# A change to a kernel

A Trainium2 kernel in raw Bass. Each change is traced through the code before it is run; then its result is given, and at the end why.

## The inputs

From the reference program:

~~~python
D_MODEL = 1024
BATCH = 1
SEQ = 256
DEPTH = 2
F32 = jnp.float32
CHUNK = 64
N_EVEN = (DEPTH + 1) // 2
N_ODD = DEPTH // 2
NORM_EPS = 1e-6
A_Q_HEADS = 8
A_KV_HEADS = 2
A_GROUP = A_Q_HEADS // A_KV_HEADS
A_HEAD_DIM = D_MODEL // 16
A_WINDOW = 128
A_WINDOW_CHUNKS = A_WINDOW // CHUNK
B_HEADS = 4
B_DK = D_MODEL // 8
B_DV = D_MODEL // 8
C_HEADS = 8
C_DK = D_MODEL // 16
C_DV = D_MODEL // 16
C_CONV = 4
D_HEADS = 4
D_DK = D_MODEL // 16
D_DV = D_MODEL // 8
ROPE_BASE = 10000.0
MOE_GROUPS = 4
MOE_EXPERTS_PER_GROUP = 8
MOE_TOP_K = 2
MOE_HIDDEN = D_MODEL // 8
EVEN_SPLITS = (A_Q_HEADS * A_HEAD_DIM, A_KV_HEADS * A_HEAD_DIM, A_KV_HEADS * A_HEAD_DIM,
               B_HEADS * B_DK, B_HEADS * B_DK, B_HEADS * B_DV, B_HEADS * B_DV)
EVEN_IN = sum(EVEN_SPLITS)
EVEN_MIX = A_Q_HEADS * A_HEAD_DIM + B_HEADS * B_DV
C_QKV = C_HEADS * (2 * C_DK + C_DV)
ODD_IN = sum(ODD_SPLITS)
ODD_MIX = C_HEADS * C_DV + D_HEADS * D_DV
~~~

The reference program's inputs, by name, type and shape:

~~~text
x: float32 [1, 256, 1024]
mix_norm: float32 [2, 1024]
moe_norm: float32 [2, 1024]
ev_w_in: float32 [1, 1024, 2816]
ev_w_out: float32 [1, 1024, 1024]
a_q_gain: float32 [1, 64]
a_k_gain: float32 [1, 64]
a_sinks: float32 [1, 8]
b_lb_logits: float32 [3, 512]
b_out_gain: float32 [1, 128]
od_w_in: float32 [1, 1024, 3600]
od_w_out: float32 [1, 1024, 1024]
c_conv_w: float32 [1, 4, 1536]
c_a_log: float32 [1, 8]
c_dt_bias: float32 [1, 8]
c_out_gain: float32 [1, 64]
d_out_gain: float32 [1, 4, 128]
d_out_bias: float32 [1, 4, 128]
moe_w_rg: float32 [2, 1024, 4]
moe_b_rg: float32 [2, 4]
moe_w_re: float32 [2, 1024, 32]
moe_b_re: float32 [2, 32]
moe_w_gate: float32 [2, 4, 8, 1024, 128]
moe_w_up: float32 [2, 4, 8, 1024, 128]
moe_w_down: float32 [2, 4, 8, 128, 1024]
~~~

## The kernel

This version passes the check below. Parts that the changes do not touch are left out, as marked.

~~~python
from contextlib import ExitStack
import numpy as np
import concourse.bass as bass
from concourse import mybir
F32 = mybir.dt.float32
F32R = mybir.dt.float32r
U8 = mybir.dt.uint8
ALU = mybir.AluOpType
ACT = mybir.ActivationFunctionType
AX = mybir.AxisListType.X
P = 128
T = 256
NT = T // P
D = 1024
KT = D // P
CH = 64
# ... lines 17 to 19 left out
G, E = 4, 8
SLOTS = 4
SLOT = 3 * D
UNITS = 6
UNIT = D
C_ID, C_TRIU, C_SLOW, C_STRIU, C_ONES, C_NEG, C_IOTA = (i * P for i in range(7))
# ... lines 26 to 36 left out
QUADS = 8
# ... lines 38 to 40 left out
NTD_SLOT = 1
# ... lines 42 to 84 left out
LOGITS = (4, 6)
def program(nc, x, mix_norm, moe_norm, ev_w_in, ev_w_out, a_q_gain, a_k_gain, a_sinks, b_lb_logits,
# ... lines 87 to 90 left out
    with ctx:
# ... lines 92 to 108 left out
        X = sb("X", [P, NT, D])
        CT = sb("CT", [P, C_END])
        MK = sb("MK", [P, len(LEVELS), P], U8)
        MKC = sb("MKC", [P, 6, CH], U8)
# ... lines 113 to 126 left out
        RB = BC[:, 88:160].rearrange("p (l n) -> p l n", l=2)
        ident = CT[:, C_ID:C_ID + P]
# ... lines 129 to 142 left out
        HTL = m.take("HTL", [P, KT, T], F32R)
# ... lines 144 to 174 left out
        SL = m.take("SL", [P, 12, T])
# ... lines 176 to 185 left out
        XC = at("XC", [P, 2, 8, 64], ht + 4096)
        QC = at("QC", [P, 2, 8, 64], ht + 12288)
        YC = at("YC", [P, 8, NT, 64], gb)
        NTD = at("NTD", [P, 8, 384], base + NTD_SLOT * SLOT * 4)
# ... lines 190 to 211 left out
        SIL = m.take("SIL", [P, 2, P])
        HID = m.take("HID", [P, 2, P])
# ... lines 214 to 217 left out
        PS = ctx.enter_context(nc.psum_tensor("PS", [P, 8, 512], F32))
        sems = {}
        cnt = {}
        def sem(name):
            if name not in sems:
                sems[name] = ctx.enter_context(nc.semaphore(name))
            return sems[name]
        def done(ins, name, n=1):
            ins.then_inc(sem(name), n)
            cnt[name] = cnt.get(name, 0) + n
            return cnt[name]
        def linker(eng, name):
            def link(ins, also=None):
                if also is not None:
                    eng.wait_ge(sem(also), done(ins, also))
                else:
                    eng.wait_ge(sem(name), done(ins, name))
# ... lines 235 to 262 left out
        NORM_BANK = (0, 1, 2, 3, 6, 7, 1, 2)
# ... lines 264 to 464 left out
        def split_hi(act, i, j):
# ... lines 466 to 476 left out
            done(nc.scalar.activation(hi, raw, ACT.Copy, scale=1.0 if gain is None else gain), "unit_hi")
# ... lines 478 to 493 left out
        def product(ps, ah, al, bh, bl, start, stop):
            nc.tensor.matmul(ps, ah, bh, start=start, stop=False)
            nc.tensor.matmul(ps, ah, bl, start=False, stop=False)
            return nc.tensor.matmul(ps, al, bh, start=False, stop=stop)
# ... lines 498 to 538 left out
        MOV, MOF, MSL, MGS, MOG, MRS, MGR = mw(32), mw(2), mw(40), mw(10), mw(64), mw(10), mw(80)
# ... lines 540 to 548 left out
        MSQ, GC = sm(4), sm(2 * KT)
        NH, MS, MSE, RS, MSC = sm(64), sm(2), sm(2), sm(2), sm(6)
# ... lines 551 to 557 left out
        def rsqrt(pool, link, name, out, ss, tmp, scale, n=1, rows=slice(0, P)):
# ... lines 559 to 567 left out
        def _(pool):
# ... lines 569 to 609 left out
            for c in range(2):
                rows = slice(CH * c, CH * c + CH)
                link(nc.gpsimd.tensor_copy(MKC[rows, :, :], MKF[rows, 0:6, rows]), also="mask")
            link(nc.gpsimd.memset(RST[:, :], 1.0))
            done(nc.gpsimd.memset(RST[:, :].rearrange("p (c t) -> p c t", t=CH)[:, :, 0:1], 0.0), "b_rst")
# ... lines 615 to 621 left out
            for L in range(2, 9):
# ... lines 623 to 636 left out
                elif L == 7:
                    v, dv = (a.rearrange("p (n c) -> p n c", c=P) for a in (bf, d))
                    done(nc.gpsimd.tensor_copy(dv[:, :, CH:], v[:, :, CH:]), "b_d")
                    done(nc.gpsimd.tensor_tensor(out=dv[:, :, 0:CH], in0=v[:, :, CH - 1:CH].to_broadcast([P, 8, CH]),
                                                 in1=v[:, :, 0:CH], op=ALU.subtract), "b_d")
                else:
                    v, dv = LB[:, :, :], d.rearrange("p (h t) -> p h t", h=4)
                    sh = [P, 4, CH]
# ... lines 645 to 668 left out
            for c in range(2):
                rows = slice(CH * c, CH * c + CH)
                pool.wait_ge(sem("hT_ps"), 20)
                link(nc.gpsimd.tensor_copy(YC[rows, :, :, :].rearrange("p h i t -> p (h i) t"),
                                           bc(ident[rows, rows], 1, [CH, 16, CH])), also="c_yi")
# ... lines 674 to 695 left out
            for i in range(NT):
                link(nc.gpsimd.memset(UT[CH:P, 2 * i, :, 0:CH], 0.0), also="c_uz")
# ... lines 698 to 700 left out
            for g in range(2):
                hs = slice(4 * g, 4 * g + 4)
                pool.wait_ge(sem(f"c_Y{g}"), 5)
                link(nc.gpsimd.tensor_copy(UT[CH:P, 0::2, hs, CH:P], YC[CH:P, hs, :, :].rearrange("p h i t -> p i h t")), also="c_ys")
# ... lines 705 to 712 left out
        def _(act):
# ... lines 714 to 726 left out
            def norm_hi(layer, kb):
                for k in (2 * kb, 2 * kb + 1):
                    act.wait_ge(sem("hT_ps"), 12 * layer + k + 1)
                    done(nc.scalar.activation(HTH[:, k, :], PS[:, NORM_BANK[k], 0:T], ACT.Copy,
                                              scale=GC[:, KT * layer + k:KT * layer + k + 1]), "hT_hi")
            def lhs_hi(n, pieces):
                for at, kb, bank in pieces:
                    act.wait_ge(sem("hT_ps"), 12 * (n // 2) + 8 + at + 1)
                    done(nc.scalar.activation(HTH[:, 2 * kb:2 * kb + 2, :], PS[:, bank, :].rearrange("p (k t) -> p k t", k=2),
                                              ACT.Copy), "hT_hi")
            def evacuate(layer, c):
                kind, c0, w = CHUNKS[layer][c]
                o = outs_before[layer, "in", c]
                for n in range(NT if kind == "tok" else w // P):
                    chunk_done(act, layer, "in", c)
                    ps = PS[:, bank_of(layer, "in", c, n), :]
                    if kind == "tok":
                        dst = (TM[:, n, c0 - 1536:c0 - 1536 + w] if layer else
                               TA[:, n, c0:c0 + w] if c0 < 768 else TB[:, n, c0 - 1792:c0 - 1792 + w])
                        done(nc.scalar.activation(dst, ps[:, 0:w], ACT.Copy), "proj_ev")
                    elif layer:
                        act.wait_ge(sem("c_pad"), 1)
                        done(nc.scalar.activation(CB[:, 3 * c + n, 3:3 + T], ps[:, 0:T], ACT.Copy), "proj_ev")
                    else:
                        blk = (c0 - 768) // P + n
                        if blk < 4:
                            nc.scalar.activation(TQ[:, blk, :], ps[:, 0:T], ACT.Tanh, scale=0.5)
                            done(nc.scalar.activation(QR[:, blk, :], ps[:, 0:T], ACT.Copy), "proj_ev")
                        else:
                            done(nc.scalar.activation(TF[:, blk - 4, :], ps[:, 0:T], ACT.Tanh, scale=0.5), "proj_ev")
# ... lines 757 to 776 left out
            def router_input(l):
                def transposed(b):
                    act.wait_ge(sem("m_T"), 4 * l + b + 1)
                    done(nc.scalar.activation(HTF[:, 2 * b:2 * b + 2, :],
                                              PS[:, ROUTER_T[l] + b % 2, :].rearrange("p (k t) -> p k t", k=2),
                                              ACT.Copy), "m_ht")
# ... lines 783 to 788 left out
                def gather_hi(c):
                    _, c0, w = OUT_CHUNKS[c]
                    done(nc.scalar.activation(HH[:, :, :].rearrange("p i (k q) -> p i k q", k=KT)[:, :, :, c0 // KT:(c0 + w) // KT],
                                              X[:, :, c0:c0 + w].rearrange("p i (q k) -> p i k q", k=KT), ACT.Copy), "m_hh")
# ... lines 793 to 802 left out
            def moe(l):
# ... lines 804 to 806 left out
                def gathered(g):
                    w = T if g < G else SPILL
                    for u in range(5):
# ... lines 810 to 812 left out
                        if u < 4:
                            nc.scalar.activation(GT[:, g % 2, 2 * u, 0:w], src[:, 0:w], ACT.Copy,
                                                 scale=GP[:, l, 2 * u:2 * u + 1])
                            done(nc.scalar.activation(GT[:, g % 2, 2 * u + 1, 0:w], src[:, T:T + w], ACT.Copy,
                                                      scale=GP[:, l, 2 * u + 1:2 * u + 2]), "g_ev")
                        else:
                            dst = PTR[:, 2 * g:2 * g + 2, :].rearrange("p q t -> p (q t)") if g < G else PTRS[:, :]
                            done(nc.scalar.activation(dst, src[:, 0:2 * w], ACT.Copy), "g_ev")
# ... lines 821 to 828 left out
                def hidden_T(t):
                    act.wait_ge(sem("hid_T"), PARTS * l + t + 1)
                    o = P * (t % 2)
                    done(nc.scalar.activation(HIDT[:, t % 2, :], PS[:, 1, o:o + P], ACT.Copy), "hid_c")
                def y_hi(t):
                    act.wait_ge(sem("comb"), 4 * (PARTS * l + t))
                    for b in range(2):
                        act.wait_ge(sem("dn"), downs(l, ORDER[t]) - (1 - b) * (4 if ORDER[t] < QUADS else 1))
                        done(nc.scalar.activation(YH[:, 512 * b:512 * b + 512], PS[:, 2 + b, :], ACT.Copy), "y_hi")
# ... lines 838 to 847 left out
            def overflow(l):
                act.wait_ge(sem("m_ovi"), l + 1)
                over = act.value_load(OVI[0:1, l, 0:1], min_val=0, max_val=1)
                with act.If(over > 0):
                    with act.Fori(0, G * E) as e:
                        act.wait_ge(sem(f"ov{l}_pe"), 3 * e + 1)
                        for i in range(NT):
                            ins = nc.scalar.activation(SIL[:, i, :], PS[:, 0, T * i:T * i + P], ACT.Silu, scale=RS[:, i:i + 1])
                        done(ins, f"ov{l}_act")
                        act.wait_ge(sem(f"ov{l}_pe"), 3 * e + 2)
                        done(nc.scalar.activation(HIDT[:, :, :], PS[:, 1, 0:T].rearrange("p (i n) -> p i n", i=2), ACT.Copy),
# ... lines 859 to 861 left out
            def layer0_early(c):
                if c == 2:
                    act.wait_ge(sem("pt_ps"), 2)
                    done(nc.scalar.activation(PT[:, 0:80], PS[:, 7, 0:80], ACT.Copy), "pt")
# ... lines 866 to 869 left out
            act.wait_ge(sem("pt"), done(nc.scalar.activation(GC, PS[:, 7, 0:2 * KT], ACT.Copy), "pt"))
# ... lines 871 to 894 left out
            def q_rows(n):
                act.wait_ge(sem("a_T"), n + 1)
                done(nc.scalar.activation(QT[:, 2 * n:2 * n + 2, :], PS[:, 4 + n, :].rearrange("p (a t) -> p a t", a=2),
                                          ACT.Copy, scale=PT[:, 60:61]), "a_QT")
            def k_rows():
                act.wait_ge(sem("a_T"), 3)
                done(nc.scalar.activation(KTT[:, :, :], PS[:, 4, :].rearrange("p (a t) -> p a t", a=2), ACT.Copy,
                                          scale=PT[:, 61:62]), "a_QT")
            def swapped_values():
                act.wait_ge(sem("proj_ev"), outs_before[0, "in", 5])
                done(nc.scalar.activation(VS[0:64, :], TA[0:64, 1, 640:768], ACT.Copy), "a_vs")
                done(nc.scalar.activation(VS[64:128, :], TA[64:128, 0, 640:768], ACT.Copy), "a_vs")
# ... lines 907 to 914 left out
            def probs_T(i):
                act.wait_ge(sem("a_PT"), 2 * i + 2)
                b = (4, 2)[i]
                done(nc.scalar.activation(PTS[:, i, :, :], PS[:, b:b + 2, :].rearrange("p a (h t) -> p (a h) t", t=P), ACT.Copy),
                     "a_PTS")
            def own_state():
                act.wait_ge(sem("b_cp"), 7)
                act.wait_ge(sem("b_mm"), 8)
                done(nc.scalar.activation(AT[0:64, :, :, CH:].rearrange("p i h t -> p (i h) t"),
                                          PS[0:64, 7, :].rearrange("p (n t) -> p n t", n=8), ACT.Copy), "b_off")
            def first_state():
                act.wait_ge(sem("b_mm"), 9)
                done(nc.scalar.activation(AXB[:, :, :], PS[:, 6, :].rearrange("p (h t) -> p h t", h=4), ACT.Copy), "b_off")
# ... lines 928 to 977 left out
            out_splits(4)
            lhs_hi(1, A_PIECES)
            squares(0)
            squares(1)
            output_gate()
            out_splits(5, 6, 7)
            lhs_hi(1, B_PIECES)
            out_splits(8, 9, 10, 11)
            router_input(0)
            if stop == 1:
                return
            moe(0)
            if stop == 2:
                return
            first_split(1)
            norm(2)
            def conv_tanh(c):
                act.wait_ge(sem("c_conv"), 3 * c + 3)
                done(nc.scalar.activation(CB[:, 3 * c:3 * c + 3, 0:T], SL[:, 3 * c:3 * c + 3, :], ACT.Tanh, scale=0.5), "c_tanh")
            def layer1_early(c):
                if 2 <= c < 6:
                    conv_tanh(c - 2)
                if c == 6:
                    act.wait_ge(sem("c_xa"), 3)
                    link(nc.scalar.activation(XE, XB_, ACT.Exp, scale=-1.0))
                    done(nc.scalar.activation(EA, ALOG, ACT.Exp), "c_sp")
                    done(nc.scalar.activation(XE, XE, ACT.Ln, bias=1.0), "c_sp")
                    act.wait_ge(sem("c_silu"), 3)
                    done(nc.scalar.activation(SQC[:, :, :], SL[:, 0:8, :], ACT.Square), "c_sqc")
                if c == 7:
                    act.wait_ge(sem("sumsq"), 4)
                    done(nc.scalar.activation(LNK.rearrange("p (i n) -> p i n", i=2),
                                              CSS.rearrange("p (i n) -> p i n", i=2)[:, :, 8:16], ACT.Ln), "c_lnk")
                if c == 9:
                    act.wait_ge(sem("c_ga"), 5)
                    done(nc.scalar.activation(GA[:, :, :], GA[:, :, :], ACT.Exp), "c_gexp")
            def layer1_middle(c, j):
                if (c, j) == (8, 1):
                    for b in range(2):
                        act.wait_ge(sem("d_T"), b + 1)
                        done(nc.scalar.activation(QTD[:, 2 * b:2 * b + 2, :], PS[:, 6 + b, :].rearrange("p (a t) -> p a t", a=2),
                                                  ACT.Copy), "d_QT")
            in_projection(1, len(CHUNKS[1]), layer1_early, layer1_middle)
            evacuate(1, len(CHUNKS[1]) - 1)
# ... lines 1022 to 1035 stand in the diff
                if L == 6:
                    ins = nc.scalar.activation(to[CH:P], ps[CH:P], ACT.Copy)
                else:
                    h = 2 ** L
                    both = to.rearrange("p (q a c) -> p q a c", a=2, c=h)
                    src = ps[:, 0:256].rearrange("p (q c) -> p q c", c=h)
                    if L == 1:
                        ins = nc.scalar.activation(both, bc(src, 2, [P, 256 // h, 2, h]), ACT.Copy)
                    else:
                        ins = nc.scalar.activation(both[:, :, 0, :], src, ACT.Copy)
                done(ins, f"c_Qs{g}")
            def solved(i, g, n):
                act.wait_ge(sem("c_U"), n)
                o = 256 * i
                done(nc.scalar.activation(U[:, i, 4 * g:4 * g + 4, :],
                                          PS[:, 2 * i + g, o:o + 256].rearrange("p (h n) -> p h n", h=4), ACT.Copy), "c_Us")
# ... lines 1052 to 1066 stand in the diff
                    for g in range(2):
                        hs = slice(4 * g, 4 * g + 4)
                        act.wait_ge(sem(f"c_Y{g}"), 5)
                        done(nc.scalar.activation(UT[0:CH, 0::2, hs, 0:CH], YC[0:CH, hs, :, :].rearrange("p h i t -> p i h t"),
                                                  ACT.Copy), "c_ul")
                if L == 2:
                    act.wait_ge(sem("d_xc"), 1)
                    done(nc.scalar.activation(SQD[:, :, :], QRD[:, :, :, :].rearrange("p i h n -> p i (h n)"), ACT.Square), "d_sq")
            act.wait_ge(sem("d_mix"), 1)
            act.wait_ge(sem("d_O"), 2)
            out_split(1, 0)
            solved(0, 0, 1)
            solved(0, 1, 2)
            lhs_hi(3, D_PIECES)
            out_split(1, 1)
            squares(0, 0, 1)
            solved(1, 0, 3)
            squares(1, 0, 2)
            out_split(1, 2)
            solved(1, 1, 4)
            squares(0, 1, 3)
            out_split(1, 3)
            squares(1, 1, 4)
            lhs_hi(3, C_PIECES[0:1])
            out_split(1, 4)
            out_split(1, 5)
            lhs_hi(3, C_PIECES[1:2])
            for n in range(6, 12):
                out_split(1, n)
            router_input(1)
            if stop == 3:
                return
            moe(1)
        @block.vector
        def _(dve):
            link = linker(dve, "dve_step")
            def tt(out, a, b, op):
                return nc.vector.tensor_tensor(out=out, in0=a, in1=b, op=op)
            def ts(out, a, s1, op0, s2=None, op1=None):
                if op1 is None:
                    return nc.vector.tensor_scalar(out=out, in0=a, scalar1=s1, scalar2=None, op0=op0)
                return nc.vector.tensor_scalar(out=out, in0=a, scalar1=s1, scalar2=s2, op0=op0, op1=op1)
            def stt(out, a, s, b, op0, op1):
                return nc.vector.scalar_tensor_tensor(out=out, in0=a, scalar=s, in1=b, op0=op0, op1=op1)
            def total(out, a, op=ALU.add):
                return nc.vector.tensor_reduce(out=out, in_=a, axis=AX, op=op)
            MUL, ADD, SUB = ALU.mult, ALU.add, ALU.subtract
            def norm(n):
                if n == 0:
                    dve.wait_ge(sem("gain_in"), 32)
                for i in range(NT):
                    dve.wait_ge(sem("rs"), n + i + 1)
                    done(ts(DGR[:, i, :], ident, RS[:, i:i + 1], MUL), "dg")
            def norm_lo(layer, kb):
                for k in (2 * kb, 2 * kb + 1):
                    dve.wait_ge(sem("hT_hi"), 12 * layer + k + 1)
                    ins = stt(HTL[:, k, :], PS[:, NORM_BANK[k], 0:T], GC[:, KT * layer + k:KT * layer + k + 1],
                              HTH[:, k, :].bitcast(F32), MUL, SUB)
                done(ins, "hT_lo")
# ... lines 1126 to 1143 left out
            def out_add(layer, c):
                _, c0, w = OUT_CHUNKS[c]
                for n in range(NT):
                    chunk_done(dve, layer, "out", c)
                    ins = tt(X[:, n, c0:c0 + w], PS[:, bank_of(layer, "out", c, n), 0:w], X[:, n, c0:c0 + w], ADD)
                    done(ins, "proj_ev")
# ... lines 1150 to 1161 left out
            def moe(l):
                def ranks(vals, n, k, low, most, out):
# ... lines 1164 to 1167 left out
                    link(stt(fb, fa, 0.0, bc(CT[:, low:low + k * k], 1, [P, n, k * k]), ALU.is_equal, MUL))
# ... lines 1169 to 1179 left out
                for i in range(NT):
                    ins = stt(lg[:, i, :], PS[:, LOGITS[l] + i, 0:G + G * E], RS[:, i:i + 1], RB[:, l, :], MUL, ADD)
                link(ins)
# ... lines 1183 to 1239 left out
                def gate_slots(g):
                    dve.wait_ge(sem("m_gg"), (G + 1) * l + NTH[g] + 1)
                    if g < G:
                        ps = PS[:, 1, 256 + 10 * g:266 + 10 * g].rearrange("p (q j) -> p q j", q=2)
                        blk = MSL[:, 0:8].rearrange("p (q j) -> p q j", q=2)
                        nc.vector.tensor_copy(MRS[:, 2 * g:2 * g + 2].unsqueeze(2), ps[:, :, 4:5])
                        link(tt(blk, ps[:, :, 0:4], bc(CT[:, C_BLK:C_BLK + 4], 1, [P, 2, 4]), MUL))
                        done(total(MGS[:, 2 * g:2 * g + 2], blk), "m_gs")
                    else:
                        ps = PS[:, 1, 300:340].rearrange("p (q j) -> p q j", q=QUADS)
                        nc.vector.tensor_copy(MRS[:, QUADS:PARTS], ps[:, 0, 4:5])
                        link(tt(MSL[:, 0:32].rearrange("p (q j) -> p q j", q=QUADS), ps[:, :, 0:4],
# ... lines 1252 to 1282 left out
            def overflow(l):
                dve.wait_ge(sem("m_ovi"), l + 1)
                over = dve.value_load(OVI[0:1, l, 0:1], min_val=0, max_val=1)
                with dve.If(over > 0):
# ... lines 1287 to 1295 left out
                    with dve.Fori(0, G * E) as e:
# ... lines 1297 to 1301 left out
                        for i in range(NT):
                            ins = stt(HID[:, i, :], SIL[:, i, :], MOG[:, G * E * i:G * E * (i + 1)][:, bass.ds(e, 1)],
                                      PS[:, 0, T * i + P:T * i + T], MUL, MUL)
                        done(ins, f"ov{l}_dve")
                        dve.wait_ge(sem(f"ov{l}_pe"), 3 * e + 3)
                        for i in range(NT):
                            for b in range(2):
                                xs = X[:, i, 512 * b:512 * b + 512]
                                ins = tt(xs, PS[:, 2 + 2 * i + b, :], xs, ADD)
                        done(ins, f"ov{l}_dve")
# ... lines 1312 to 1360 left out
            def diagonal():
                dve.wait_ge(sem("b_mm"), 1)
                done(tt(at8, PS[:, 4:6, :].rearrange("p i (h t) -> p (i h) t", h=4), bc(ident, 1, [P, 8, P]), MUL), "b_cp")
# ... lines 1364 to 1480 left out
            def conv(c):
                dve.wait_ge(sem("proj_ev"), outs_before[1, "in", c] + 3)
                for tap in range(4):
                    for b in range(3 * c, 3 * c + 3):
                        w = PT[:, tap * 12 + b:tap * 12 + b + 1]
                        src = CB[:, b, tap:tap + T]
                        if tap == 0:
                            ins = ts(SL[:, b, :], src, w, MUL)
                        else:
                            ins = stt(SL[:, b, :], src, w, SL[:, b, :], MUL, ADD)
                        if tap == 3:
                            done(ins, "c_conv")
                        elif b == 3 * c + 2:
                            link(ins)
# ... lines 1495 to 1503 left out
            def layer1_small(c):
# ... lines 1505 to 1516 left out
                    dve.wait_ge(sem("c_st"), 1)
                    done(ts(CSS, PS[:, 7, 0:32], 4 * EPS, ADD), "sumsq")
                    dve.wait_ge(sem("sumsq"), 4)
                    link(ts(EPSR.rearrange("p (i n) -> p i n", i=2), CSS.rearrange("p (i n) -> p i n", i=2)[:, :, 0:8],
                            256 * EPS, MUL))
                    dve.wait_ge(sem("c_lnk"), 1)
                    link(tt(SPL.rearrange("p (i h) -> p i h", i=2), XE.rearrange("p (i m h) -> p i m h", i=2, m=2)[:, :, 1, :],
                            LNK.rearrange("p (i h) -> p i h", i=2), ADD))
                    dve.wait_ge(sem("c_b"), 1)
                    link(tt(BCOL[:, 0:16], PS[:, 6, 0:16], SPL, ADD), also="c_rb")
                    link(tt(BCOL[:, 16:24], PS[:, 6, 16:24], SPL[:, 0:8], SUB), also="c_rb")
                if c == 8:
                    dve.wait_ge(sem("c_row"), 1)
                    rows = [PS[:, 4 + 2 * i:6 + 2 * i, :].rearrange("p a (h t) -> p (a h) t", t=P) for i in range(2)]
                    tri = [GA[:, :, 0:P], GA[:, :, 2 * P:3 * P]]
                    for i in range(NT):
                        link(tt(tri[i], rows[i], bc(BCOL[:, 8 * i:8 * i + 8], 2, [P, 8, P]), SUB), also="c_ga")
                    done(tt(GA[:, :, P:2 * P], rows[1], bc(BCOL[:, 16:24], 2, [P, 8, P]), ADD), "c_ga")
                    for i in range(NT):
                        done(tt(tri[i], tri[i], bc(CT[:, C_NEG:C_NEG + P], 1, [P, 8, P]), ADD), "c_ga")
            in_projection(1, len(CHUNKS[1]), lambda c: (layer1_early(c), layer1_small(c)))
            def negated(g):
                dve.wait_ge(sem("c_kk"), g + 1)
                if g:
                    done(stt(NTD[:, 6:8, :], PS[:, 2:4, 0:384], -1.0, GA[:, 6:8, :], MUL, MUL), "c_nt")
                    done(stt(NTD[:, 4:6, :], PS[:, 4:6, 0:384], -1.0, GA[:, 4:6, :], MUL, MUL), "c_nt")
                else:
                    done(stt(NTD[:, 0:4, :], PS[:, 4:8, 0:384], -1.0, GA[:, 0:4, :], MUL, MUL), "c_nt")
                dve.wait_ge(sem("c_nt"), 2 * g + 1)
                hs = slice(4 * g, 4 * g + 4)
                for c in range(2):
                    rows = slice(CH * c, CH * c + CH)
                    src = NTD[rows, hs, :].rearrange("p h (a t) -> p h a t", t=CH)[:, :, c::4, :]
                    done(nc.vector.copy_predicated(YC[rows, hs, :, :],
                                                   MKC[rows, 0, :].unsqueeze(1).unsqueeze(1).to_broadcast([CH, 4, 2, CH]), src), "c_ones")
            def inverse_level(g, L):
                dve.wait_ge(sem(f"c_Z{g}"), L)
                hs = slice(4 * g, 4 * g + 4)
                if L < 6:
                    c = 2 ** (L + 1)
                    sh = [P, 8, CH // c, c // 2]
                    to = YC[:, hs, :, :].rearrange("p h i (m c) -> p (h i) m c", c=c)[:, :, :, c // 2:]
                    m1 = MKC[:, L, :].rearrange("p (m c) -> p m c", c=c)[:, :, c // 2:]
                    z = PS[:, 4 + g, 0:256].rearrange("p (n m c) -> p n m c", n=8, c=c // 2)
                    done(nc.vector.copy_predicated(to, m1.unsqueeze(1).to_broadcast(sh), z), f"c_Y{g}")
# ... lines 1562 to 1567 stand in the diff
                hs = slice(2 * r, 2 * r + 2)
                done(tt(ATD[:, hs, 0:T], PS[:, 6:8, 0:T], dec[:, hs, :], MUL), "d_at")
                done(tt(ATD[:, hs, T:384], PS[:, 6:8, T:384], dec[:, hs, 0:P], MUL), "d_at")
            def query_scores(r):
                dve.wait_ge(sem("c_qkp"), r + 1)
                hs = slice(2 * r, 2 * r + 2)
                done(tt(GA[:, hs, :], PS[:, 6:8, 0:384], GA[:, hs, :], MUL), "c_at")
            def residue(g, n):
                dve.wait_ge(sem("c_R"), n)
                hs = slice(4 * g, 4 * g + 4)
                done(tt(R1[:, hs, :], PS[:, 2 + g, 0:256].rearrange("p (h n) -> p h n", h=4), VB[:, 1, hs, :], ADD), "c_R1")
            def norm_sum(i, g, n):
                dve.wait_ge(sem("c_osq"), n)
                c4 = COS_[:, 8 * g + 4 * i:8 * g + 4 * i + 4]
                link(total(c4, sc[:, i, 256 * g:256 * g + 256].rearrange("p (h n) -> p h n", n=64)))
                done(stt(c4, c4, 1.0 / 64, EPSR[:, 8 * i + 4 * g:8 * i + 4 * g + 4], MUL, ADD), "sumsq")
            def gated(i, g, n):
                dve.wait_ge(sem("root"), 5 + n)
                cs = slice(256 * g, 256 * g + 256)
                c4 = COS_[:, 8 * g + 4 * i:8 * g + 4 * i + 4]
                link(tt(sc[:, i, cs].rearrange("p (h n) -> p h n", n=64), out_ps(i, g).rearrange("p (h n) -> p h n", n=64),
                        bc(c4, 2, [P, 4, 64]), MUL))
                done(tt(TM[:, i, cs], sc[:, i, cs], SG[:, i, cs], MUL), "mix")
            o8 = PS[:, 6:8, :].rearrange("p i (h n) -> p (i h) n", n=P)
            xc8 = QRD[:, :, :, :].rearrange("p i h n -> p (i h n)").rearrange("p (a n) -> p a n", n=P)
            xc2 = QRD[:, :, :, :].rearrange("p i h n -> p i (h n)")
            tg = TMP[:, :, :, :].rearrange("p i h n -> p i (h n)")
            dve.wait_ge(sem("c_gexp"), 1)
            dve.wait_ge(sem("unit_lo"), slot_units[slot_of[1, "in", len(CHUNKS[1]) - 1]])
            dve.wait_ge(sem("c_yi"), 2)
            dve.wait_ge(sem("mask"), 3)
# ... lines 1599 to 1615 stand in the diff
                done(tt(VB[:, i, :, :], PS[:, 6 + i, :].rearrange("p (h n) -> p h n", h=8),
                        bc(SVC[:, 8 * i:8 * i + 8], 2, [P, 8, 64]), MUL), "c_vb")
# ... lines 1618 to 1631 stand in the diff
            inverse_level(0, 5)
            inverse_level(1, 5)
            done(tt(TM[:, :, 1552:2064], xc2, tg, MUL), "d_mix")
            query_scores(2)
            inverse_level(0, 6)
            inverse_level(1, 6)
            query_scores(3)
            out_split(1, 0)
            lhs_lo(3, D_PIECES)
            residue(0, 1)
            out_split(1, 1)
            residue(1, 2)
            norm_sum(0, 0, 1)
            norm_sum(1, 0, 2)
            gated(0, 0, 1)
            out_split(1, 2)
            gated(1, 0, 2)
            norm_sum(0, 1, 3)
            out_split(1, 3)
            lhs_lo(3, C_PIECES[0:1])
            norm_sum(1, 1, 4)
            gated(0, 1, 3)
            gated(1, 1, 4)
            out_split(1, 4)
            out_split(1, 5)
            lhs_lo(3, C_PIECES[1:2])
            out_split(1, 6)
            out_split(1, 7)
            out_split(1, 8)
            out_split(1, 9)
            out_add(1, 0)
            out_split(1, 10)
            out_split(1, 11)
            out_add(1, 1)
            out_finish(1)
            if stop == 3:
                return
            moe(1)
        @block.tensor
        def _(pe):
            mm = nc.tensor.matmul
            def transposes(b, dst_src, name):
                for dst, src in dst_src:
                    last = nc.tensor.transpose(dst, src, ident)
                done(last, name)
            def lhs(src, ready, pieces):
                for i in range(NT):
                    ready(i)
                    for _, kb, bank in pieces:
                        for kk in range(2):
                            at = kk * T + i * P
                            last = nc.tensor.transpose(PS[:, bank, at:at + P], src(i, 2 * kb + kk), ident)
                        if i:
                            done(last, "hT_ps")
            def parameters(c):
                if c == 1:
                    pe.wait_ge(sem("ct_in"), 16)
                    pe.wait_ge(sem("par_in"), 16 * N_PAR)
                    done(nc.tensor.transpose(PS[:, 7, 0:80], ROWS[0:80, :], ident[0:80, 0:80]), "pt_ps")
# ... lines 1691 to 1699 left out
            def warm(n):
                for _ in range(n):
                    mm(PS[:, 6, 0:128], ident, ident, start=True, stop=True)
# ... lines 1703 to 1720 left out
            def router_T(l, ks):
                for k in ks:
# ... lines 1723 to 1725 left out
                    for i in range(NT):
                        o = (k % 2) * T + i * P
                        last = nc.tensor.transpose(PS[:, ROUTER_T[l] + b % 2, o:o + P], X[:, i, k * P:(k + 1) * P], ident)
                    if k % 2:
                        done(last, "m_T")
            def moe(l):
# ... lines 1732 to 1743 left out
                for _ in range(3):
                    mm(PS[:, 0, :], ident, CT[:, C_DEC:C_DEC + 512], start=True, stop=True)
# ... lines 1746 to 1752 left out
                mm(PS[:, 0, 0:256], ident, CT[:, C_DEC:C_DEC + 256], start=True, stop=True)
                def gather(g):
# ... lines 1755 to 1757 left out
                    for u in range(5):
# ... lines 1759 to 1768 left out
                        else:
                            for qq in range(w // P):
                                for i in range(NT):
                                    last = nc.tensor.transpose(bank[:, qq * T + i * P:qq * T + (i + 1) * P],
                                                               pf[:, i, qq * P:(qq + 1) * P].bitcast(F32), ident)
# ... lines 1774 to 1805 left out
                def hidden_T(t):
# ... lines 1807 to 1810 left out
                    done(nc.tensor.transpose(PS[:, 1, P * (t % 2):P * (t % 2) + P], HID[:, t % 2, :], ident), "hid_T")
# ... lines 1812 to 1839 left out
                for t in range(PARTS):
# ... lines 1841 to 1843 left out
                    if t + 1 == PARTS - 1:
                        pe.wait_ge(sem("g_ev"), 5 * (G + 1) * (l + 1))
                        for _ in range(2):
                            mm(PS[:, 6, :], ident, CT[:, C_DEC:C_DEC + 512], start=True, stop=True)
# ... lines 1848 to 1877 left out
            done(nc.tensor.transpose(PS[:, 7, 0:2 * KT], GR[0:2 * KT, :], ident[0:2 * KT, 0:2 * KT]), "pt_ps")
# ... lines 1879 to 1892 left out
            def b_level(L):
# ... lines 1894 to 1897 left out
                for i in range(NT):
                    for h in range(4):
                        fr = m[:, h * T + i * P:h * T + (i + 1) * P]
                        n = 4 * i + h
                        last = mm(PS[:, 6 + L % 2, CH * n:CH * (n + 1)].rearrange("p (m c) -> p m c", c=c // 2),
# ... lines 1903 to 1905 left out
            def own_state():
                pe.wait_ge(sem("b_ml"), 7)
                pe.wait_ge(sem("b_cp"), 6)
                for i in range(NT):
                    for h in range(4):
                        o = h * T + i * P
                        last = mm(PS[0:64, 7, (4 * i + h) * CH:(4 * i + h + 1) * CH], ML[:, 1, o:o + CH], ML[:, 1, o + CH:o + P],
# ... lines 1913 to 1932 left out
            def scores(i):
# ... lines 1934 to 1937 left out
                for a in range(4):
                    for par, half in ((0, 0), (1, 1), (0, 1), (1, 0)):
                        r = slice(64 * par, 64 * par + 64)
                        c = 2 * i + half
                        q = QT[r, a, c * CH:(c + 1) * CH]
                        ps = PS[64 * half:64 * half + 64, b + par, a * P:(a + 1) * P]
                        g = (2 * a + par) // 4
                        if half:
                            last = mm(ps, q, KTT[r, g, (c - 1) * CH:(c + 1) * CH], start=True, stop=True)
                        else:
                            mm(ps[:, 0:CH], q, KTT[r, g, c * CH:(c + 1) * CH], start=True, stop=True)
                            if c:
                                last = mm(ps[:, CH:], q, KTT[r, g, (c - 1) * CH:c * CH], start=True, stop=True)
                            else:
                                last = mm(ps[:, CH:], CT[r, C_ONES:C_ONES + CH], CT[r, C_NEG:C_NEG + 1].to_broadcast([CH, CH]),
# ... lines 1953 to 1958 left out
            def attention_T():
# ... lines 1960 to 1962 left out
                for g in range(2):
                    out4 = PS[:, g, :].rearrange("p (a t) -> p a t", a=2)
                    for i in range(NT):
                        for half in range(2):
                            v = VS if (i, half) == (1, 0) else TA[:, i, 640:768]
                            ts = slice((2 * i + half) * CH, (2 * i + half + 1) * CH)
                            for par in range(2):
                                n = 4 * par + 2 * g
                                last = mm(out4[64 * par:64 * par + 64, :, ts], v[:, g * 64:(g + 1) * 64],
                                          PTS[:, i, n:n + 2, half * CH:(half + 1) * CH], start=True, stop=True)
# ... lines 1973 to 2076 left out
                if c == 8:
                    pe.wait_ge(sem("c_ga"), 3)
                    pe.wait_ge(sem("c_silu"), 4)
                    key_scores(0)
            in_projection(1, len(CHUNKS[1]), layer1_small)
            def retention_scores(r):
                if r:
                    pe.wait_ge(sem("d_at"), 2 * r)
                for h in (2 * r, 2 * r + 1):
                    rows = slice(64 * (h % 2), 64 * (h % 2) + 64)
                    k, q = QTD[rows, 2 + h // 2, :], QTD[rows, h // 2, :]
                    mm(PS[:, 6 + h % 2, 0:T], k[:, 0:P], q, start=True, stop=True)
                    last = mm(PS[:, 6 + h % 2, T:384], k[:, P:T], q[:, P:T], start=True, stop=True)
                done(last, "d_S")
            def retention_out():
                pe.wait_ge(sem("d_at"), 4)
                for i in range(NT):
                    for h in range(4):
                        hs, vs = slice(h * P, (h + 1) * P), slice(1040 + h * P, 1040 + (h + 1) * P)
                        last = mm(PS[:, 6 + i, hs], ATD[:, h, 256 * i:256 * i + P], TM[:, i, vs], start=True, stop=i == 0)
                        if i:
                            last = mm(PS[:, 6 + i, hs], ATD[:, h, P:2 * P], TM[:, 0, vs], start=False, stop=True)
                    done(last, "d_O")
            def values_T():
                pe.wait_ge(sem("d_xc"), 1)
                for i in range(NT):
                    for j in range(4):
                        last = nc.tensor.transpose(PS[:, 6 + i, j * P:(j + 1) * P], SL[:, 8 + j, i * P:(i + 1) * P], ident)
                done(last, "c_vt")
            def query_scores(r):
                if r == 0:
                    pe.wait_ge(sem("c_vb"), 2)
                else:
                    pe.wait_ge(sem("c_at"), r)
                for h in (2 * r, 2 * r + 1):
                    rows = slice(64 * (h % 2), 64 * (h % 2) + 64)
                    k, q = SL[rows, 4 + h // 2, :], SL[rows, h // 2, :]
                    mm(PS[:, 6 + h % 2, 0:T], k[:, 0:P], q, start=True, stop=True)
                    last = mm(PS[:, 6 + h % 2, T:384], k[:, P:T], q[:, P:T], start=True, stop=True)
                done(last, "c_qkp")
            low, high = halves = [slice(0, CH), slice(CH, P)]
            def group(g):
                return [(i, h, 2 * (h % 4) + i) for h in range(4 * g, 4 * g + 4) for i in range(NT)]
            def split_blocks(a, L):
# ... lines 2121 to 2147 stand in the diff
                done(last, f"c_Q{g}")
            def inverse_Z(g, L):
                pe.wait_ge(sem(f"c_Qs{g}"), L)
                for i, h, n in group(g):
                    if L < 6:
                        for rows in halves:
                            last = mm(half_blocks(4 + g, n, rows, L), QC[rows, g, n, :],
                                      split_blocks(YC[rows, h, i, :], L)[:, :, 2 ** L:], start=True, stop=True)
                    else:
                        last = mm(PS[low, 4 + g, CH * n:CH * n + CH], QC[high, g, n, :], YC[high, h, i, :], start=True, stop=True)
                done(last, f"c_Z{g}")
            def solved(i, g, rhs):
                for h in range(4 * g, 4 * g + 4):
                    hs = slice(256 * i + (h % 4) * 64, 256 * i + (h % 4) * 64 + 64)
                    last = mm(PS[:, 2 * i + g, hs], UT[:, 2 * i, h, :], rhs[:, h, :], start=True, stop=True)
                done(last, "c_U")
            def first_rows(g):
                pe.wait_ge(sem("c_uz"), 2)
                pe.wait_ge(sem("c_ul"), g + 1)
                pe.wait_ge(sem("c_ys"), g + 1)
                pe.wait_ge(sem(f"c_Y{g}"), 6)
                solved(0, g, VB[:, 0, :, :])
            def residue(g, n):
                pe.wait_ge(sem("c_Us"), n)
                for h in range(4 * g, 4 * g + 4):
                    last = mm(PS[:, 2 + g, (h % 4) * 64:(h % 4) * 64 + 64], NTD[:, h, P:2 * P], U[:, 0, h, :], start=True, stop=True)
                done(last, "c_R")
            def second_rows(g):
                pe.wait_ge(sem("c_R1"), g + 1)
                solved(1, g, R1[:, :, :])
            def outputs(i, g, n):
                pe.wait_ge(sem("c_Us"), n)
                pe.wait_ge(sem("c_at"), 2 * g + 2)
                for h in range(4 * g, 4 * g + 4):
                    o = out_ps(i, g)[:, (h % 4) * 64:(h % 4) * 64 + 64]
                    last = mm(o, GA[:, h, P * i:P * i + P], U[:, 0, h, :], start=True, stop=i == 0)
                    if i:
                        last = mm(o, GA[:, h, 2 * P:], U[:, 1, h, :], start=False, stop=True)
                done(last, "c_O")
            def mixed(i, k):
                return TM[:, i, k * P:(k + 1) * P] if k < 4 else TM[:, i, 1552 + (k - 4) * P:1552 + (k - 3) * P]
            pe.wait_ge(sem("c_nt"), 1)
            retention_scores(0)
            pe.wait_ge(sem("proj_ev"), proj_total[1])
            key_scores(1)
# ... lines 2193 to 2200 stand in the diff
                    retention_out()
                inverse_Z(0, L)
                inverse_Z(1, L)
                if L == 2:
                    values_T()
                if L >= 3:
                    query_scores(L - 3)
            first_rows(0)
            first_rows(1)
            pe.wait_ge(sem("c_at"), 4)
            lhs(mixed, lambda i: pe.wait_ge(sem("d_mix"), 1), D_PIECES)
            residue(0, 1)
            outputs(0, 0, 1)
            residue(1, 2)
            second_rows(0)
            outputs(1, 0, 3)
            pe.wait_ge(sem("hT_lo"), 14)
            out_units(1, (0,))
            outputs(0, 1, 2)
            second_rows(1)
            out_units(1, (1,))
            outputs(1, 1, 4)
            lhs(mixed, lambda i: pe.wait_ge(sem("mix"), 3 + i), C_PIECES[0:1])
            pe.wait_ge(sem("hT_lo"), 15)
            out_units(1, (2, 3, 4))
            lhs(mixed, lambda i: pe.wait_ge(sem("mix"), 5 + i), C_PIECES[1:2])
            out_units(1, (5,))
            pe.wait_ge(sem("hT_lo"), 16)
            out_units(1, (6, 7))
            pe.wait_ge(sem("proj_ev"), outs_before[1, "out", 1])
            router_T(1, (0, 1, 2))
            out_units(1, (8, 9, 10, 11))
            pe.wait_ge(sem("proj_ev"), outs_before[1, "out", 2])
            router_T(1, (3, 4, 5))
            if stop == 3:
                return
            moe(1)
INPUTS = ["x", "mix_norm", "moe_norm", "ev_w_in", "ev_w_out", "a_q_gain", "a_k_gain", "a_sinks", "b_lb_logits",
          "b_out_gain", "od_w_in", "od_w_out", "c_conv_w", "c_a_log", "c_dt_bias", "c_out_gain", "d_out_gain",
          "d_out_bias", "moe_w_rg", "moe_b_rg", "moe_w_re", "moe_b_re", "moe_w_gate", "moe_w_up", "moe_w_down"]
STOP = 4
def kernel(**inputs):
    import concourse.bacc as bacc
    from concourse.bass_utils import run_bass_kernel_spmd
# ... lines 2245 to 2253 left out
~~~

## The check

Each version is built for the chip and then run in the instruction-level simulator with its race detector on. The run must end, and the outputs must be finite and agree with the reference within bounds. A version can fail by a data race, a semaphore race, a deadlock, NaN or inf, wrong values, a read of memory that it has not written, or a refusal by the build. The simulator fills memory that was never written with NaN and refuses most reads of bytes that still belong to an earlier tile. The race detector takes semaphore waits and drains, with what follows from them, as order. Queue order serves between TensorE's matmuls and transposes, except in the row-tile case below; on another engine it does not order a compute instruction's write after an earlier compute instruction's read, whatever the distance. It also counts as data races, when nothing orders them, two engines on one PSUM bank and 32-partition quadrant, reads included; two matmuls from different row tiles of one tiling mode into one bank and quadrant; and two Pool instructions in which different Q7 cores both read or both write the same 16 partitions, the cores being counted from each operand's start partition. A wait on an engine's compute instruction covers its earlier compute instructions. Most reads of SBUF or PSUM bytes last written under another tensor's name are refused, padding included.

## Change 1, to the kernel above

~~~diff
--- before.py
+++ after.py
@@ -1022,14 +1022,10 @@
             act.wait_ge(sem("proj_ev"), proj_total[1])
             chunk_done(act, 1, "in", len(CHUNKS[1]) - 1)
             act.wait_ge(sem("hT_lo"), 12)
-            def inverse_X(g, L):
-                act.wait_ge(sem(f"c_T{g}"), L)
-                to, ps = (a.rearrange("p n t -> p (n t)") for a in (XC[:, g], PS[:, g:g + 1, :]))
-                if L < 6:
-                    ins = nc.scalar.activation(to[:, 0:256], ps[:, 0:256], ACT.Copy)
-                else:
-                    ins = nc.scalar.activation(to[0:CH], ps[0:CH], ACT.Copy)
-                done(ins, f"c_X{g}")
+            def inverse_X(g):
+                act.wait_ge(sem(f"c_T{g}"), 1)
+                to, ps = (a.rearrange("p n t -> p (n t)") for a in (XC[0:CH, g], PS[0:CH, g:g + 1, :]))
+                done(nc.scalar.activation(to, ps, ACT.Copy), f"c_X{g}")
             def inverse_Q(g, L):
                 act.wait_ge(sem(f"c_Q{g}"), L)
                 to, ps = (a.rearrange("p n t -> p (n t)") for a in (QC[:, g], PS[:, 2 + g:3 + g, :]))
@@ -1052,15 +1048,14 @@
             def squares(i, g, n):
                 act.wait_ge(sem("c_O"), n)
                 done(nc.scalar.activation(sc[:, i, 256 * g:256 * g + 256], out_ps(i, g), ACT.Square), "c_osq")
-            inverse_X(0, 1)
-            inverse_X(1, 1)
             inverse_Q(0, 1)
             inverse_Q(1, 1)
             done(nc.scalar.activation(SG[:, :, :], TM[:, :, 0:512], ACT.Silu), "gate_t")
             done(nc.scalar.activation(TMP[:, :, :, :].rearrange("p i h n -> p i (h n)"), TM[:, :, 1552:2064], ACT.Silu), "gate_t")
             for L in range(2, 7):
-                inverse_X(0, L)
-                inverse_X(1, L)
+                if L == 6:
+                    inverse_X(0)
+                    inverse_X(1)
                 inverse_Q(0, L)
                 inverse_Q(1, L)
                 if L == 6:
@@ -1562,6 +1557,13 @@
                 else:
                     z = PS[0:CH, 4 + g, :].rearrange("p (h i t) -> p i h t", h=4, i=2)
                     done(nc.vector.tensor_copy(UT[0:CH, 0::2, hs, CH:P], z), f"c_Y{g}")
+            def inverse_T(g, L):
+                if L == 1:
+                    dve.wait_ge(sem("c_ones"), 2 * g + 2)
+                else:
+                    dve.wait_ge(sem(f"c_Y{g}"), L - 1)
+                done(nc.vector.transpose(XC[:, g, :, :].rearrange("p n t -> p (n t)"),
+                                         YC[:, 4 * g:4 * g + 4, :, :].rearrange("p h i t -> p (h i t)")), f"c_X{g}")
             dec = CT[:, C_DEC:C_DEC + 4 * T].rearrange("p (h t) -> p h t", h=4)
             def retention_scores(r):
                 dve.wait_ge(sem("d_S"), r + 1)
@@ -1599,17 +1601,23 @@
             negated(0)
             dve.wait_ge(sem("proj_ev"), proj_total[1])
             chunk_done(dve, 1, "in", len(CHUNKS[1]) - 1)
+            inverse_T(0, 1)
             retention_scores(0)
             negated(1)
+            inverse_T(1, 1)
             retention_scores(1)
             inverse_level(0, 1)
+            inverse_T(0, 2)
             inverse_level(1, 1)
+            inverse_T(1, 2)
             dve.wait_ge(sem("d_O"), 2)
             link(total(DMU, o8))
             link(ts(DMU, DMU, 1.0 / P, MUL))
             done(tt(xc8, o8, bc(DMU, 2, [P, 8, P]), SUB), "d_xc")
             inverse_level(0, 2)
+            inverse_T(0, 3)
             inverse_level(1, 2)
+            inverse_T(1, 3)
             dve.wait_ge(sem("root"), 4)
             dve.wait_ge(sem("c_vt"), 1)
             for i in range(NT):
@@ -1618,14 +1626,18 @@
             dve.wait_ge(sem("d_sq"), 1)
             done(total(DSS, SQD[:, :, :].rearrange("p i (h n) -> p (i h) n", n=P)), "sumsq")
             inverse_level(0, 3)
+            inverse_T(0, 4)
             inverse_level(1, 3)
+            inverse_T(1, 4)
             query_scores(0)
             dve.wait_ge(sem("root"), 5)
             link(tt(xc8, xc8, bc(DRS, 2, [P, 8, P]), MUL))
             dve.wait_ge(sem("dg_in"), 32)
             link(tt(xc2, xc2, bc(DG[:, :], 1, [P, 2, 512]), MUL))
             inverse_level(0, 4)
+            inverse_T(0, 5)
             inverse_level(1, 4)
+            inverse_T(1, 5)
             query_scores(1)
             link(tt(xc2, xc2, bc(DB[:, :], 1, [P, 2, 512]), ADD))
             dve.wait_ge(sem("gate_t"), 2)
@@ -2121,27 +2133,18 @@
                 return a.rearrange("p (m c) -> p m c", c=2 ** (L + 1))
             def half_blocks(b, n, rows, L):
                 return PS[rows, b, 32 * n:32 * n + 32].rearrange("p (m c) -> p m c", c=2 ** L)
-            def inverse_T(g, L):
-                if L == 1:
-                    pe.wait_ge(sem("c_ones"), 2 * g + 2)
-                else:
-                    pe.wait_ge(sem(f"c_Y{g}"), L - 1)
+            def inverse_last_T(g):
+                pe.wait_ge(sem(f"c_Y{g}"), 5)
                 for i, h, n in group(g):
-                    if L < 6:
-                        for rows in halves:
-                            last = mm(half_blocks(g, n, rows, L), YC[rows, h, i, :],
-                                      split_blocks(ident[rows, rows], L)[:, :, 0:2 ** L], start=True, stop=True)
-                    else:
-                        last = mm(PS[low, g, CH * n:CH * n + CH], YC[low, h, i, :], ident[low, low], start=True, stop=True)
+                    last = mm(PS[low, g, CH * n:CH * n + CH], YC[low, h, i, :], ident[low, low], start=True, stop=True)
                 done(last, f"c_T{g}")
             def inverse_Q(g, L):
                 pe.wait_ge(sem(f"c_X{g}"), L)
-                xc = XC[:, g].rearrange("p n t -> p (n t)")
                 for i, h, n in group(g):
                     if L < 6:
                         for c, rows in enumerate(halves):
-                            last = mm(PS[rows, 2 + g, 32 * n:32 * n + 32], NTD[rows, h, 256 * i + CH * c:256 * i + CH * c + CH],
-                                      xc[rows, 32 * n:32 * n + 32], start=True, stop=True)
+                            last = mm(half_blocks(2 + g, n, rows, L), NTD[rows, h, 256 * i + CH * c:256 * i + CH * c + CH],
+                                      split_blocks(XC[rows, g, n, :], L)[:, :, 0:2 ** L], start=True, stop=True)
                     else:
                         last = mm(PS[high, 2 + g, CH * n:CH * n + CH], NTD[low, h, 256 * i + CH:256 * i + P], XC[low, g, n, :],
                                   start=True, stop=True)
@@ -2193,8 +2196,9 @@
             retention_scores(1)
             pe.wait_ge(sem("c_nt"), 3)
             for L in range(1, 7):
-                inverse_T(0, L)
-                inverse_T(1, L)
+                if L == 6:
+                    inverse_last_T(0)
+                    inverse_last_T(1)
                 inverse_Q(0, L)
                 inverse_Q(1, L)
                 if L == 1:
~~~

### Trace

1. Hunks in order.
 - ACT: `inverse_X(g, L)` becomes `inverse_X(g)`, one copy of PS[0:64, bank g, 0:512] to XC[0:64, g], waiting c_T{g} >= 1 and incrementing c_X{g}.
 - ACT schedule: the L=1..5 calls go; at L == 6 both calls precede `inverse_Q`.
 - DVE: new `inverse_T(g, L)`, a `nc.vector.transpose` from YC[:, 4g:4g+4] to XC[:, g], incrementing c_X{g}.
 - DVE schedule: ten calls, L=1..5 for each g.
 - PE: `inverse_T` becomes `inverse_last_T(g)`, level 6 only; `inverse_Q` for L<6 reads strided columns of XC and writes through `half_blocks`.
 - PE schedule: `inverse_last_T` only at L == 6.

2. Operand of the new transpose. XC is [P, 2, 8, 64], so XC[:, g] flattens to [128, 512]. YC is [P, 8, NT, 64], so YC[:, 4g:4g+4] flattens in (h i t) order to [128, 512]. `group(g)` numbers n = 2*(h%4)+i, which is that order, so block n lands at columns 64n. Both sides are SBUF, both dims are multiples of 32, and both come from `at` with no dtype named, unlike HTL with its F32R. The Trainium skill describes VectorE's transpose as 32x32 blocks, SBUF to SBUF; it states no dtype limit for it. Nothing printed makes the operand illegal.

3. Does a blockwise transpose suffice where the PE gave a full 64x64 one? VectorE gives independently transposed 32x32 blocks (the Trainium skill's VectorE page), so an off-diagonal 32x32 block would stay in its place. YC starts as `bc(ident[rows, rows], 1, [CH, 16, CH])`, an identity in each 64x64. `negated` writes only under MKC level 0, and `inverse_level(g, L)` writes under mask `MKC[:, L, :]` in columns c//2 onward of blocks of c = 2^(L+1). The mask's building lines are left out; the level scheme makes it confine writes to blocks of c. Before T at L=1 the blocks are 2 wide; at L=3, 8 wide; at L=5, after `inverse_level(g, 4)`, 32 wide. So through L=5 every nonzero sits in a diagonal 32x32 block, and the blockwise result equals Y^T. Level 6 has 64-wide blocks, and there the PE path is kept, on the low half. Values agree.

4. Column selection in `inverse_Q`. Formerly PE packed Y^T's first-half columns into 32 per n. Now `split_blocks(XC[rows, g, n, :], L)[:, :, 0:2 ** L]` picks them directly: L=1 gives [64, 16, 2], L=3 [64, 4, 8], L=5 [64, 1, 32]. `half_blocks(2 + g, n, rows, L)` gives 32/2^L groups of 2^L: 16x2, 4x8, 1x32. Shapes match and the output bytes are the same contiguous 32 columns; eight n fill 256 columns on both halves, which ACT's `inverse_Q` reads. Low rows write partitions 0-63 and high rows 64-127, so the two row tiles touch different quadrants.

5. Is XC free when DVE first writes it? XC is at ht + 4096, 8192 bytes long in all (2*8*64*4 = 4096 bytes would be the true figure).

6. Correction to step 5: 2*8*64 = 1024 elements is 4096 bytes, so XC spans ht+4096 to ht+8192. HTH's placement is left out; if it starts at ht, that is HTH k=4..7. ACT's earlier guards were proj_ev total, chunk_done and hT_lo >= 12. `inverse_T(0, 1)` follows `dve.wait_ge(sem("proj_ev"), proj_total[1])` and `chunk_done(dve, 1, "in", ...)`. ACT's `evacuate(1, last)` is its last act before, and the proj_ev total covers ACT's earlier instructions; chunk_done covers PE's projection reads. The remaining reader is DVE's own `norm_lo`, and queue order would not serve for a write after a read. That stt signals hT_lo, and the projection's matmuls need HTL; their wait line is left out, but chunk_done comes behind them. The order therefore comes through PE.

7. Reads and overwrites of YC on DVE. `inverse_T(g, 1)` waits c_ones >= 2g+2: negated(0) raises it to 2, negated(1) to 4, each call placed after. For L=2..5 the wait c_Y{g} >= L-1 covers the preceding `inverse_level`, so same-engine read-after-write has its semaphore. The reverse, `inverse_level(g, L)` writing YC that `inverse_T(g, L)` read: it waits c_Z{g} >= L, Z(L) waits c_Qs{g} >= L, ACT waits c_Q{g} >= L, and PE's Q waits `c_X{g} >= L`, the transpose's own increment. That cycle of waits closes every level. YC itself was filled entirely by Pool, with c_yi >= 2 waited earlier.

8. Overwrites of XC. T(g, L) overwrites what Q(g, L-1) read. Its c_Y{g} >= L-1 follows c_Z{g} >= L-1, a PE instruction later than that Q. At L=6 ACT's write waits c_T{g} >= 1, issued by PE after Q(g, 5), which had itself waited on DVE's fifth increment; write after write is ordered too. Later ACT's `lhs_hi(3, D_PIECES)` waits hT_ps from PE work behind all Q.

9. c_X{g} now has two incrementers. DVE gives 1..5, ACT gives the sixth. Can ACT's arrive early and satisfy a lower wait? ACT needs c_T{g}, PE needs c_Y{g} >= 5, which needs c_Z{g} >= 5, hence Q(5), hence c_X{g} >= 5. Only one order exists. No printed line waits c_T above 1; left-out lines are not guessed at.

10. Bank contents at L=6. `inverse_last_T(g)` writes PS[low, g, 64n:64n+64] for n=0..7, all 512 columns of partitions 0-63; ACT reads exactly those. Banks 0 and 1 are next written by `first_rows` after c_Y{g} >= 6, which lies behind Q(6) and so behind ACT's read. Q at L=1 writes banks 2 and 3 only after `pe.wait_ge(sem("c_nt"), 3)`, when negated(1) has read them.

11. Deadlock trace. DVE: T(0,1), retention_scores(0), negated(1), T(1,1), retention_scores(1), then inverse_level(0,1). PE: retention_scores, key_scores(1), c_nt 3, Q(0,1), Q(1,1), retention_out (d_at 4 is already due), Z. At L=3 PE needs c_X{g} >= 3, given after inverse_level(g,2) and before the c_vt wait; query_scores(0) needs c_vb 2, earlier on DVE than inverse_level(0,3), while the PE issues Z(·,3) before it. At L=4 and 5 T stands ahead of DVE's query_scores(0) and (1). At L=6 PE waits c_Y 5, then ACT supplies X before `inverse_Q(0, 6)`. No cycle.

12. Removed ACT waits on c_T for L=1..5: each was followed by a wait on c_Q{g}, a later PE point, so SG, TMP, QC and d_sq lose no order.

13. Weighing. No fault is found in the printed lines. The riskiest new access is DVE's write of XC over the projection's operand bytes, closed by `chunk_done(dve, 1, "in", len(CHUNKS[1]) - 1)` with the proj_ev wait. Residual doubt lies in the transpose builder's dtype rules and left-out aliases. The forecast is a pass.

Verdict before the run: it passes the check (chance of passing: 85 in 100).

### Result

The version passed the check. It also gave the right result on a Trainium2 chip.

## Why change 1 passed

A near version failed with a data race:

~~~text
RaceCondition: Single-core race (core 0)
WRITE(XC_100) without proper synchronization with prior op READ(HTH_64) which is PE instruction #2063, but this WRITE is only synchronized with PE instructions through #2037.
Prior Instruction I-5492 :  PE Matmult out=[dt.float32@PS_set:[[4096, 128], [1, 144]]] in=[dt.float32r@WL_51_set+4096:[[6144, 128], [1, 144]], dt.float32r@HTH_64_set+1024:[[2048, 128], [1, 128]]] start_tensor_calc=False stop_tensor_calc=False tile_size=(128, 128) tile_position=(0, 0) 
Current Instruction I-2519 : DVE StreamTranspose wait:S[c_ones]>=2 out=[dt.float32@XC_100_set:[[1024, 128], [1, 512]]] in=[dt.float32@YC_102_set:[[1024, 128], [1, 512]]]  update:S[c_X0]++1
~~~

From that version to this one:

~~~diff
--- before.py
+++ after.py
@@ -1600,7 +1600,7 @@
             dve.wait_ge(sem("mask"), 3)
             negated(0)
-            inverse_T(0, 1)
             dve.wait_ge(sem("proj_ev"), proj_total[1])
             chunk_done(dve, 1, "in", len(CHUNKS[1]) - 1)
+            inverse_T(0, 1)
             retention_scores(0)
             negated(1)
~~~

The place most likely to break is the first `inverse_T(0, 1)`. It moves the first write of `XC` for group 0 from ACT to the vector engine, and `XC` overlays `HTH` bytes that the layer 1 projection matmuls still read. ACT's old path stood behind proj_ev, `chunk_done` and hT_lo waits. The vector engine's protection is `dve.wait_ge(sem("proj_ev"), proj_total[1])` and `chunk_done(dve, 1, "in", len(CHUNKS[1]) - 1)`, which now come before the call.

In the near version the call stood above both lines, behind `negated(0)`. Its own wait, c_ones >= 2, is on increments that the vector engine itself makes in `negated(0)`, so it adds no PE work newer than what `negated(0)` had waited for. The message names the pair: the StreamTranspose I-2519 writes XC_100 while PE instruction #2063 (I-5492) reads HTH_64, and the write is synchronized with PE only through #2037. Moving the call below the two waits is the only difference. The body of `chunk_done` is left out, so which of the two waits suffices is not shown. The deciding rule, from the check's statement and the message, is that a write needs a semaphore path from the earlier read on another engine.

Elsewhere the blockwise transpose is sound: through level 5 every nonzero lies in a diagonal 32x32 block, and level 6 keeps the PE path.

The trace in hindsight. The forecast was right. Step 6 decided it: it found the overlay of `XC` on `HTH` and closed it with the proj_ev and `chunk_done` waits, the lines that the call stood above in the near version. Step 13 named this as the riskiest access.

Step 5 is false in "8192 bytes long in all": 2*8*64*4 is 4096 bytes; step 6 corrected it.

Step 6 assumed where `HTH` starts and relied on the unseen body of `chunk_done`. The message confirms that `XC` overlaps `HTH`; its read at offset 1024 of rows of 2048 fits k=4. Step 3 rested on the left-out mask building. Step 2 left the transpose's dtype open. The passing run and the right result on the chip settle these for this kernel.

To carry over. When a buffer overlaid on matmul operands gets its first write from a different engine, check that the new writer's own queue waits, before that write, for the last matmul that reads the old bytes; the data's own semaphore may reach only older matmuls.
